# A change to a kernel

A Trainium2 kernel in Tile for eight cores. Each change is traced through the code before it is run; then its result is given, and at the end why.

## The inputs

From the reference program:

~~~python
D_MODEL = 1024
BATCH = 1
SEQ = 256
DEPTH = 2
NORM_EPS = 1e-6
CONV_WIDTH = 4
DN_HEADS = 4
DN_HEAD_DIM = 128
DN_WIDTH = DN_HEADS * DN_HEAD_DIM
DN_CHUNK = 64
MB_HEADS = 4
MB_HEAD_DIM = 128
MB_WIDTH = MB_HEADS * MB_HEAD_DIM
MB_BLOCK = 256
MB_TOP_K = 3
MB_QUERY_BLOCK = 16
MB_SCALE = MB_HEAD_DIM ** -0.5
ROPE_THETA = 500000.0
ROPE_DIMS = MB_HEAD_DIM // 4
LRU_WIDTH = 512
LRU_GROUPS = 8
LRU_GROUP_DIM = LRU_WIDTH // LRU_GROUPS
LRU_C = 8.0
N_BRANCH = 3
FFN_HIDDEN = -(-8 * D_MODEL // (3 * 256)) * 256
IN_SPLIT_WIDTHS = (DN_WIDTH, DN_WIDTH, DN_WIDTH, DN_WIDTH, DN_HEADS, DN_HEADS,
                   MB_WIDTH, MB_WIDTH, MB_WIDTH, LRU_WIDTH, LRU_WIDTH, N_BRANCH * D_MODEL)
IN_COLS = sum(IN_SPLIT_WIDTHS)
kernel_name = 'hybrid_deltanet_moba_rglru_block'
~~~

The reference program's inputs, by name, type and shape, before any split over the cores:

~~~text
x: bfloat16 [1, 256, 1024]
norm_mix: bfloat16 [2, 1024]
w_in: bfloat16 [2, 1024, 7688]
b_gate: bfloat16 [2, 3072]
dn_conv: bfloat16 [2, 4, 1536]
dn_a_log: bfloat16 [2, 4]
dn_dt_bias: bfloat16 [2, 4]
dn_norm: bfloat16 [2, 128]
dn_out: bfloat16 [2, 512, 1024]
mb_out: bfloat16 [2, 512, 1024]
lru_conv_w: bfloat16 [2, 4, 512]
lru_conv_b: bfloat16 [2, 512]
lru_w_r: bfloat16 [2, 8, 64, 64]
lru_b_r: bfloat16 [2, 512]
lru_w_i: bfloat16 [2, 8, 64, 64]
lru_b_i: bfloat16 [2, 512]
lru_lambda: bfloat16 [2, 512]
lru_out: bfloat16 [2, 512, 1024]
w_o: bfloat16 [2, 1024, 1024]
norm_ffn: bfloat16 [2, 1024]
ffn_in: bfloat16 [2, 1024, 5632]
ffn_down: bfloat16 [2, 2816, 1024]
norm_final: bfloat16 [1024]
~~~

## The kernel

This version passes the check below. Parts that the changes do not touch are left out, as marked.

~~~python
import math
import numpy as np
import ml_dtypes
import concourse.bass as bass
from concourse import mybir
BF = mybir.dt.bfloat16
F32 = mybir.dt.float32
I32 = mybir.dt.int32
A = mybir.AluOpType
F = mybir.ActivationFunctionType
AX = mybir.AxisListType
GROUP = [list(range(8))]
ALL = ("core_a", "core_b", "hbm")
T = 256
PRI = 400
TS = 260
HX = 130
EPS = 1e-6
LN_EXP = "natural_log_exp_and_others"
def input_shard_spec():
    return {
        "dn_a_log": (None, ("core_a", "core_b")),
# ... lines 23 to 40 left out
    later = p[None, :] > p[:, None]
# ... lines 42 to 61 left out
def kernel(tc, ins, outs):
# ... lines 63 to 70 left out
    NOSYNC = mybir.DependencyInfo(mybir.DependencyClass.NoSync, mybir.DependencyReason.DATA)
    with tc.sbuf_pool(name="w", bufs=1) as wp, tc.sbuf_pool(name="s", bufs=1) as sp, \
            tc.psum_pool(name="pp", bufs=1) as pp:
        def ps_pj():
            return pp.tile([128, 512], F32, name="pj", tag="pj", bufs=4)
        def ps_dn():
            return pp.tile([128, 512], F32, name="dn", tag="dn", bufs=4)
        last_mm = {}
        def after(i, j, why):
            tc.add_manual_dep(i.ins, j.ins.name, NOSYNC, reason=why)
        def mm(key, o, lhsT, rhs, start, stop, chain=False):
            i = nc.tensor.matmul(o, lhsT, rhs, start=start, stop=stop)
            prev = last_mm.get(id(key))
            if prev is not None and (start or chain):
                after(i, prev[1], "bank order")
            last_mm[id(key)] = (key, i)
            return i
        def group(key, o, pairs):
            n = len(pairs)
            for i, (l, r) in enumerate(pairs):
                mm(key, o, l, r, i == 0, i == n - 1)
        act = nc.scalar.activation
        ts = nc.vector.tensor_scalar
        stt = nc.vector.scalar_tensor_tensor
        tt = nc.vector.tensor_tensor
        def halves(a):
            return a.rearrange("p (h t) -> p h t", h=2)
        def warm(n, behind=None):
            p = ps_dn()
            for _ in range(n):
                i = mm(p, p[:], ones[:], junkw[:], True, True)
                if behind is not None:
                    after(i, behind, "idle")
        tanhs = []
        in_set = [None]
        def ln_exp_set(behind=None):
            if in_set[0] is None or tanhs:
                i = nc.scalar.preload_act_table_set(LN_EXP)
                for j in tanhs + ([behind] if behind is not None else []):
                    after(i, j, "table set")
                tanhs.clear()
                in_set[0] = i
            return in_set[0]
        def tanh_set(*behind):
            i = nc.scalar.preload_act_table_set("exp_and_others")
            for j in behind:
                after(i, j, "table set")
            tanhs.append(i)
            return i
        def act_after(pre, *a, **k):
            i = act(*a, **k)
            after(i, pre, "table set")
            return i
        def tanh(*a, **k):
            i = act(a[0], a[1], F.Tanh, **k)
            tanhs.append(i)
            return i
        x = ins["x"]
        pre = ln_exp_set()
        ones = wp.tile([128, 128], BF, name="ones")
        nc.vector.memset(ones[:], 1.0)
        junkw = wp.tile([128, 512], BF, name="junkw")
        nc.vector.memset(junkw[:], 1.0)
        warm(14)
        xt = sp.tile([128, 2, 1024], BF, name="xt", tag="xg")
        xsrc = x[0].rearrange("(h p) d -> p h d", p=128)
        cb = wp.tile([128, 1056], BF, name="cb")
        rowA = wp.tile([64, 128], BF, name="rowA")
        rowN = wp.tile([8, 128], BF, name="rowN")
        rowB = wp.tile([32, 128], BF, name="rowB")
        adt = wp.tile([1, 4], BF, name="adt")
# ... lines 142 to 152 left out
        ident = cb[:, 0:128]
# ... lines 154 to 158 left out
        cr = wp.tile([32, 512], F32, name="cr")
# ... lines 160 to 162 left out
        phase = [0]
        def load(o, i):
            if phase[0] == 0:
                dq.dma_start(out=o, in_=i)
            else:
                held[phase[0]].append((o, i))
        def release(n, behind):
            for o, i in held[n]:
                d = dq.dma_start(out=o, in_=i)
                tc.add_manual_dep(d.ins, behind.ins.name, mybir.DependencyInfo(
                    mybir.DependencyClass.Sync, mybir.DependencyReason.DATA), reason="loads behind an exchange")
        W = []
        K0, Q0, V0, LY0, LX0, Z0, MV0, MQ0, MK0, G0 = 0, 128, 256, 384, 448, 512, 576, 640, 768, 896
        for l in range(2):
            w = {}
            win = wp.tile([128, 8, 1280], BF, name=f"win{l}")
            wab = wp.tile([128, 8, 8], BF, name=f"wab{l}")
            src = ins["w_in"][l].rearrange("(k p) c -> p k c", p=128)
            def ld(c0, n, off):
                load(win[:, :, c0:c0 + n], src[:, :, bass.ds(off, n)])
            phase[0] = l
# ... lines 184 to 199 left out
            wri = wp.tile([128, 2, 64], BF, name=f"wri{l}")
            load(wri[64:128, 0, :], ins["lru_w_r"][l, 0])
            load(wri[64:128, 1, :], ins["lru_w_i"][l, 0])
            if l == 0:
# ... lines 204 to 207 left out
                load(rowB[25:27, 0:64], ins["dn_norm"][:, :])
# ... lines 209 to 220 left out
            if l == 0:
                xown = wp.tile([128, 2, 128], BF, name="xown")
                load(xown[:], x[0, :, bass.ds(pid * 128, 128)].rearrange("(h p) d -> p h d", p=128))
            phase[0] = 2 * l
            wout = wp.tile([128, 2, 8, 128], BF, name=f"wout{l}")
            load(wout[0:64, 1, :, :], ins["mb_out"][l].rearrange("(s p) d -> p s d", p=64))
            load(wout[64:128, 1, :, :], ins["lru_out"][l].rearrange("(s p) d -> p s d", p=64))
            load(wout[0:64, 0, :, :], ins["dn_out"][l].rearrange("(s p) d -> p s d", p=64))
            wo = wp.tile([128, 8, 128], BF, name=f"wo{l}")
            load(wo[:], ins["w_o"][l].rearrange("(k p) d -> p k d", p=128))
            wfi = wp.tile([128, 8, 704], BF, name=f"wfi{l}")
# ... lines 232 to 234 left out
            wfd = wp.tile([128, 3, 1024], BF, name=f"wfd{l}")
# ... lines 236 to 240 left out
        nf = wp.tile([128, 256], BF, name="nf")
        nfs = ins["norm_final"].rearrange("(f c) -> f c", f=4)
        load(nf[:], nfs.unsqueeze(0).to_broadcast([32, 4, 256]))
        epsc = wp.tile([128, 1], F32, name="epsc")
        nc.vector.memset(epsc[:], EPS)
        cf = wp.tile([128, 512], F32, name="cf")
        tri2 = cf[:, 0:256]
        onesf = cf[:, 128:256]
        strict = cf[:, 256:384]
        identf = cf[:, 384:512]
# ... lines 251 to 254 left out
        grpB = wp.tile([128, 128], F32, name="grpB")
        nc.gpsimd.tensor_copy(grpB[:], cb[:, 928:1056])
        lnh = wp.tile([128, 1], F32, name="lnh")
        nc.vector.memset(lnh[:], math.log(0.5))
        tiny = wp.tile([128, 1], F32, name="tiny")
        nc.vector.memset(tiny[:], 1.0e-30)
        powc = wp.tile([128, 4], F32, name="powc")
        nc.gpsimd.memset(powc[:, 0:2], 0.5)
        nc.gpsimd.memset(powc[:, 2:4], -0.5)
        cs = sp.tile([128, 3, TS], BF, name="cs", bufs=1)
        nc.gpsimd.memset(cs[:, :, 0:4], 0.0)
        lxs = sp.tile([128, TS], BF, name="lxs", bufs=1)
        nc.gpsimd.memset(lxs[:, 0:4], 0.0)
        xs = sp.tile([128, 2, 1024], BF, name="xs", tag="xn", bufs=1)
        st0 = wp.tile([128, 8], F32, name="st0")
        act_after(pre, xs[:, 0, :], xt[:, 0, :], F.Square, accum_out=st0[:, 0:1])
        stt(out=xs[:, 1, 0:512], in0=xt[:, 1, 0:512], scalar=1.0, in1=xt[:, 1, 0:512], op0=A.mult, op1=A.mult, accum_out=st0[:, 1:2])
# ... lines 272 to 279 left out
        colN = wp.tile([128, 8], F32, name="colN")
        colN_i = nc.vector.tensor_copy(colN[:], pca[:, 0:8])
        after(colN_i, xs_i, "tokens first")
        xw = sp.tile([128, 2, 8, HX], BF, name="xw")
# ... lines 284 to 293 left out
        colA = wp.tile([128, 64], F32, name="colA")
# ... lines 295 to 297 left out
        dtv = wp.tile([128, 2, 2], F32, name="dtv")
        nc.vector.memset(dtv[:], 0.0)
        nc.vector.tensor_copy(dtv[:, :, 0], pad[:, 2:4])
        nea = wp.tile([128, 2], F32, name="nea")
        act_after(pre, nea[:], pad[:, 0:2], F.Exp)
        ts(out=nea[:], in0=nea[:], scalar1=-1.0, scalar2=None, op0=A.mult)
        dc = wp.tile([128, 16], F32, name="dc")
        tl = wp.tile([128, 4], F32, name="tl")
# ... lines 306 to 308 left out
        ts(out=tl[:, 2:4], in0=colA[:, 32:34], scalar1=-1.0, scalar2=0.0, op0=A.mult, op1=A.max)
        tt(out=tl[:, 0:2], in0=tl[:, 0:2], in1=tl[:, 2:4], op=A.add)
        ts(out=dc[:, 4:6], in0=tl[:, 0:2], scalar1=4.0, scalar2=None, op0=A.mult)
        ts(out=dc[:, 6:8], in0=tl[:, 0:2], scalar1=-4.0, scalar2=None, op0=A.mult)
        for l in range(2):
            w = W[l]
            diag = wp.tile([128, 12, 128], BF, name=f"diag{l}")
# ... lines 316 to 322 left out
            wab2 = wp.tile([128, 8, 2], BF, name=f"wab2{l}")
            w.update(wab2=wab2)
        def wab_pick(l):
            srcab = W[l]["wab"][:].rearrange("p k (a h) -> p k a h", a=2)[:, :, :, bass.ds(head, 1)]
            i = nc.vector.tensor_copy(W[l]["wab2"][:, :, 0:1], srcab[:, :, 0, :])
            if l == 0:
                after(i, colN_i, "tokens first")
            ts(out=W[l]["wab2"][:, :, 1:2], in0=srcab[:, :, 1, :], scalar1=-1.0, scalar2=None, op0=A.mult)
        wab_pick(0)
        colB = wp.tile([128, 32], F32, name="colB")
        def setup_late():
# ... lines 334 to 339 left out
            for l in range(2):
                ldiag = wp.tile([128, 4, 64], BF, name=f"ldiag{l}")
# ... lines 342 to 345 left out
        xres = sp.tile([128, T], F32, name="xres")
        sel = wp.tile([128, 1024], BF, name="sel")
        def exchange(dst, src):
            with tc.collective(replica_groups=GROUP, shared_outs=[dst[:, 0], dst[:, 1]], sems=2) as cc:
                incs = [cc.remote_dma_broadcast_einops(dst[:, h], src[h], remote_sem=cc.sems[h], repeat="R p f -> S p R f") for h in range(2)]
                for h in range(2):
                    cc.wait_inc(cc.sems[h], incs[h], acquire=[dst[:, h]])
        xsend = []
        for i in range(3):
            t = wp.tile([128, 2, HX], BF, name=f"xsend{i}")
            nc.gpsimd.memset(t[:, :, 128:HX], 0.0)
            xsend.append(t)
        def send_half(h, xr, colw, xb):
            xsq = sp.tile([128, 128], BF, name="xsq", bufs=2)
            c = slice(h * 128, h * 128 + 128)
            act(xsq[:], xr[:, c], F.Square)
            pst = ps_dn()
            mm(pst, pst[:, 0:1], xsq[:], ones[:, 0:1], True, True)
            ts(out=xb[:, h, 0:128], in0=xr[:, c], scalar1=colw, scalar2=None, op0=A.mult)
            nc.vector.tensor_copy(xb[:, h, 128:129], pst[:, 0:1])
        red = [None]
        rb_mm = [None, None]
        def rstd_tiles():
            return sp.tile([128, 6], F32, name="rc", bufs=2), sp.tile([128, T], F32, name="rb")
        def rstd_half(h, xg, rc, rb):
            red[0] = nc.vector.tensor_reduce(out=rc[:, h:h + 1], in_=xg[:, h, :, 128], axis=AX.X, op=A.add)
            p = ln_exp_set()
            act_after(p, rc[:, 4 + h:5 + h], rc[:, h:h + 1], F.Ln, scale=1.0 / 1024, bias=epsc[:])
            act(rc[:, 2 + h:3 + h], rc[:, 4 + h:5 + h], F.Exp, scale=-0.5)
            dg = sp.tile([128, 128], F32, name="dg", bufs=2)
            ps = ps_dn()
            ts(out=dg[:], in0=identf, scalar1=rc[:, 2 + h:3 + h], scalar2=None, op0=A.mult)
            mm(ps, ps[:, 0:128], onesf, dg[:], True, True)
            rb_mm[1] = nc.vector.tensor_copy(rb[:, h * 128:h * 128 + 128], ps[:, 0:128])
        for l in range(2):
          with tc.manual_schedule(engines={nc.tensor.engine}):
# ... lines 382 to 387 left out
            def ab(b, k):
                mm(pab, pab[:, 2 * b:2 * b + 2], xw[:, b, k, 0:128], wab2[:, k, :], k == 0, k == 7)
# ... lines 390 to 396 left out
            else:
# ... lines 398 to 401 left out
                rc, rb = rstd_tiles()
                with tc.high_priority(offset=PRI):
                    for b in range(2):
                        rstd_half(b, xw, rc, rb)
                rcol = rc[:, 2:4]
                release(2, red[0])
            def evac_rb(o, p):
                if rb is None:
                    return act(o, p, F.Copy)
                return tt(out=o, in0=p, in1=rb[:], op=A.mult)
            evac_i = [None]
            def evac(b, ps, n, name):
                t = sp.tile([128, 384], BF, name=f"{name}{b}", tag=f"sv{b}", bufs=4)
                if b == 0:
                    nc.vector.tensor_copy(t[:, 0:n], ps[:, 0:n])
                else:
                    evac_i[0] = act(t[:, 0:n], ps[:, 0:n], F.Copy)
                return t
            def proj(p, o, c0, src, ks):
                for k in ks:
                    if len(src.shape) == 4:
                        mm(p, halves(o), win[:, k, c0:c0 + 128], src[:, :, k, 0:128], k == 0, k == 7)
                    else:
                        mm(p, o, win[:, k, c0:c0 + 128], src[:, k, :], k == 0, k == 7)
            H = slice(64, 128)
            L = slice(0, 64)
            ALLK = range(8)
            tk = sp.tile([128, 3, T], F32, name="tk", bufs=1)
            kq = sp.tile([128, 2, T], BF, name="kq", bufs=1)
            sqkq = sp.tile([128, 2, T], BF, name="sqkq", bufs=1)
            snd2 = sp.tile([128, T], BF, name="snd2", bufs=1)
            pv = ps_pj()
            proj(pv, pv[:, 0:T], V0, xw, ALLK)
            with tc.high_priority(offset=PRI):
                yab = sp.tile([128, 2, 2], F32, name="yab", bufs=1)
# ... lines 437 to 443 left out
                lab = sp.tile([128, 2, 2], F32, name="lab", bufs=1)
# ... lines 445 to 450 left out
                spl = sp.tile([128, 2, 2], F32, name="spl", bufs=1)
# ... lines 452 to 454 left out
                beta = sp.tile([128, 2], F32, name="beta", bufs=1)
                t_set = tanh_set(last_ln)
                act(beta[:], spl[:, :, 1], F.Exp, scale=-1.0)
                gcol = sp.tile([128, 2], F32, name="gcol", bufs=1)
# ... lines 459 to 461 left out
                gm = sp.tile([128, 3, 128], F32, name="gm", bufs=1)
# ... lines 463 to 481 left out
                ee = sp.tile([128, 384], F32, name="ee", bufs=1)
                after(act(ee[:], pe[:, 0:384], F.Exp), sq0, "keys first")
                ssk = sp.tile([128, 6], F32, name="ssk", bufs=1)
# ... lines 485 to 487 left out
                e16 = sp.tile([128, 2, 128], F32, name="e16", bufs=1)
                eof = sp.tile([128, 2, 128], F32, name="eof", bufs=1)
# ... lines 490 to 492 left out
                nud = sp.tile([128, 2, 128], BF, name="nud", bufs=1)
                nuo = sp.tile([128, 2, 128], BF, name="nuo", bufs=1)
                nld = sp.tile([128, 2, 128], BF, name="nld", bufs=1)
                nao = sp.tile([128, 2, 128], BF, name="nao", bufs=1)
                for b in range(2):
                    nud_i = stt(out=nud[:, b, :], in0=pks[b][:, 0:128], scalar=ssk[:, 4 + b:5 + b], in1=e16[:, b, :], op0=A.mult, op1=A.mult)
            if l:
                xn = sp.tile([128, 8, T], BF, name="xn", tag="xn", bufs=1)
# ... lines 501 to 510 left out
            vs = sp.tile([128, T], BF, name="vs", bufs=1)
            stt(out=vs[:], in0=tk[:, 2, :], scalar=1.0, in1=pv[:, T:2 * T], op0=A.add, op1=A.mult)
            evac_rb(lxs[:, 4:TS], plx[:, 0:T])
            with tc.high_priority(offset=PRI):
                nrm = sp.tile([128, 2], F32, name="nrm", bufs=1)
# ... lines 516 to 526 left out
                dpos = sp.tile([128, 2], F32, name="dpos", bufs=1)
# ... lines 528 to 569 left out
            qk = sp.tile([128, 2, T], BF, name="qk", bufs=1)
            act(qk[:].rearrange("p a t -> p (a t)"), pmq[:], F.Copy)
            group(plx, plx[H, T:2 * T], [(w["ldiag"][H, j, :], lxs[H, 1 + j:1 + j + T]) for j in range(4)])
            xc = sp.tile([128, T], BF, name="xc", bufs=1)
            act(xc[H, :], plx[H, T:2 * T], F.Identity, bias=colB[H, 17 + l:18 + l])
            gy = sp.tile([128, 2, T], F32, name="gy", bufs=1)
# ... lines 576 to 587 left out
            vb = sp.tile([128, 2, 128], BF, name="vb", bufs=1)
# ... lines 589 to 594 left out
            r2 = sp.tile([32, 2, T], F32, name="r2", bufs=1)
            nc.gpsimd.tensor_tensor(out=r2[:], in0=qk[0:32], in1=cosT.unsqueeze(1).to_broadcast([32, 2, T]), op=A.mult)
            r1 = sp.tile([32, 2, T], F32, name="r1", bufs=1)
# ... lines 598 to 614 left out
            tr = sp.tile([128, 2, T], F32, name="tr", bufs=1)
            tanh(tr[H, 0, :], pri[H, 0:T], scale=0.5, bias=dc[H, l:l + 1])
            tanh(tr[H, 1, :], pri[H, T:2 * T], scale=0.5, bias=dc[H, 2 + l:3 + l])
            la = sp.tile([128, 4, T], F32, name="la", bufs=1)
# ... lines 619 to 622 left out
            ui = sp.tile([128, T], F32, name="ui", bufs=1)
# ... lines 624 to 637 left out
            sm = sp.tile([128, 384], F32, name="sm", bufs=1)
            mx = sp.tile([128, 6], F32, name="mx", bufs=1)
            sc = 128 ** -0.5
            pn = sp.tile([128, 384], BF, name="pn", bufs=1)
# ... lines 642 to 663 left out
            zm = sp.tile([128, 2, 128], BF, name="zm", bufs=1)
            def zproj(b, ks):
                for k in ks:
                    mm(pzm, pzm[:, b * 128:(b + 1) * 128], xn[:, k, b * 128:(b + 1) * 128] if l else xn[:, b, k, 0:128], win[:, k, Z0:Z0 + 128], k == 0, k == 7)
# ... lines 668 to 670 left out
            tz = sp.tile([128, 2, 64], F32, name="tz", bufs=1)
            tanh(tz[:], zm[:, :, 0:64], scale=0.5)
            zg = sp.tile([128, 2, 64], F32, name="zg", bufs=1)
            stt(out=zg[:], in0=tz[:], scalar=1.0, in1=zm[:, :, 0:64], op0=A.add, op1=A.mult)
            m0 = sp.tile([128, 512], BF, name="m0", bufs=1)
            m1 = sp.tile([128, 256], BF, name="m1", bufs=1)
# ... lines 677 to 693 left out
            hs = sp.tile([128, T], F32, name="hs", bufs=1)
            nc.vector.tensor_tensor_scan(hs[H, :], la[H, 0, :], ui[H, :], 0.0, op0=A.mult, op1=A.add)
            stt(out=snd2[H, :], in0=gy[H, 0, :], scalar=0.5, in1=hs[H, :], op0=A.mult, op1=A.mult)
            tg = sp.tile([128, 3, T], BF, name="tg", bufs=1)
            pgs = {}
            def gate(b, ks=ALLK):
                if b not in pgs:
                    pgs[b] = ps_pj()
                proj(pgs[b], pgs[b][:, 0:T], G0 + 128 * b, xn, ks)
            with tc.high_priority(offset=PRI):
# ... lines 704 to 706 left out
                rv = sp.tile([128, 128], BF, name="rv", bufs=1)
                tt(out=rv[:], in0=vb[:, 1, :], in1=ps[:, 0:128], op=A.subtract)
            gate(1, range(4))
            with tc.high_priority(offset=PRI):
                ps2 = ps_dn()
                group(ps2, ps2[:, 0:128], [(t22, m1[:, 128:256])])
                mt = sp.tile([128, 128], BF, name="mt", bufs=1)
# ... lines 714 to 723 left out
            eq = sp.tile([128, 2], F32, name="eq", bufs=1)
            ts(out=eq[:], in0=psq[:, 0:2], scalar1=16.0 * 128 * EPS * 0.25, scalar2=16.0 * 128 * EPS * EPS, op0=A.mult, op1=A.add)
            ppt = ps_pj()[:].bitcast(BF)
            for i in range(3):
                nc.tensor.transpose(ppt[:, i * 128:(i + 1) * 128], pn[:, i * 128:(i + 1) * 128], ident)
            pT = sp.tile([128, 384], BF, name="pT", bufs=1)
# ... lines 730 to 734 left out
            with tc.high_priority(offset=PRI):
                ssq = sp.tile([128, 6], F32, name="ssq", bufs=1)
                jk = sp.tile([128, 2, 128], BF, name="jk", bufs=1)
                for b in range(2):
                    act(jk[:, b, :], po[:, b * 128:(b + 1) * 128], F.Square, accum_out=ssq[:, b:b + 1])
                stt(out=ssq[:, 2:4], in0=ssq[:, 0:2], scalar=1.0 / 128, in1=eq[:], op0=A.mult, op1=A.add)
                act_after(root_set, ssq[:, 2:4], ssq[:, 2:4], F.Ln)
                head_i = act(ssq[:, 4:6], ssq[:, 2:4], F.Exp, scale=-0.5)
                og = sp.tile([128, 2, 64], BF, name="og", bufs=1)
                for b in range(2):
                    stt(out=og[:, b, :], in0=po[:, b * 128:b * 128 + 64], scalar=ssq[:, 4 + b:5 + b], in1=zg[:, b, :], op0=A.mult, op1=A.mult)
            gate(2)
            with tc.high_priority(offset=PRI):
                pso = ps_dn()[:].bitcast(BF)
                for b in range(2):
                    nc.tensor.transpose(pso[0:64, b * 128:(b + 1) * 128], og[:, b, :], ident)
                snd = sp.tile([64, T], BF, name="snd", bufs=1)
                ts(out=snd[:], in0=pso[0:64, 0:T], scalar1=dc[0:64, 14 + l:15 + l], scalar2=None, op0=A.mult)
            if l == 0:
# ... lines 754 to 756 left out
                nc.vector.tensor_copy(xres[:], px[:, 0:256])
            gate(0)
            for b in (1, 2, 0):
                after(tanh(tg[:, b, :], pgs[b][:, 0:T], scale=0.5, bias=dc[:, 8 + 3 * l + b:9 + 3 * l + b]), head_i, "table set")
            ml = sp.tile([128, 8, T], BF, name="ml", tag="ml", bufs=1)
            dn8 = sp.tile([64, 8, T], BF, name="dn8", bufs=1)
            with tc.collective(replica_groups=GROUP, shared_outs=[ml[:], dn8[:]], sems=2) as cc:
                ra, rd = cc.sems
                inca = cc.remote_dma_broadcast_einops(ml[:], snd2[:], remote_sem=ra, repeat="R p f -> S p R f")
                incd = cc.remote_dma_broadcast_einops(dn8[:], snd[:], remote_sem=rd, repeat="R p f -> S p R f")
                cc.wait_inc(ra, inca, acquire=[ml[:]])
                cc.wait_inc(rd, incd, acquire=[dn8[:]])
            wout = w["wout"]
            mix = sp.tile([128, T], BF, name="mix", bufs=1)
            tmpm = sp.tile([128, T], BF, name="tmpm", bufs=2)
            pym = ps_pj()
            group(pym, pym[:, 0:T], [(wout[0:64, 1, s, :], ml[0:64, s, :]) for s in range(8)])
            stt(out=mix[:], in0=tg[:, 1, :], scalar=1.0, in1=pym[:, 0:T], op0=A.add, op1=A.mult)
            pyl = ps_pj()
            group(pyl, pyl[:, 0:T], [(wout[64:128, 1, s, :], ml[64:128, s, :]) for s in range(8)])
            stt(out=tmpm[:], in0=tg[:, 2, :], scalar=1.0, in1=pyl[:, 0:T], op0=A.add, op1=A.mult)
            tt(out=mix[:], in0=mix[:], in1=tmpm[:], op=A.add)
            tmpm = sp.tile([128, T], BF, name="tmpm", bufs=2)
            mixb = sp.tile([128, T], BF, name="mixb", bufs=1)
            mg = sp.tile([128, 2, 8, 128], BF, name="mg", tag="mg", bufs=1)
            pyds = [ps_pj(), ps_pj()]
            for h in range(2):
                c = slice(h * 128, h * 128 + 128)
                group(pyds[h], pyds[h][:, 0:128], [(wout[0:64, 0, s, :], dn8[:, s, c]) for s in range(8)])
            for h in range(2):
                c = slice(h * 128, h * 128 + 128)
                stt(out=tmpm[:, c], in0=tg[:, 0, c], scalar=1.0, in1=pyds[h][:, 0:128], op0=A.add, op1=A.mult)
                mixi = tt(out=mixb[:, c], in0=mix[:, c], in1=tmpm[:, c], op=A.add)
            warm(10)
            if l == 0:
                after(nc.vector.memset(sel[:], 0.0), mixi, "later")
                ts(out=sel[:, bass.ds(pid * 128, 128)], in0=ident, scalar1=2.0, scalar2=None, op0=A.mult)
                for i in range(12):
                    c0 = 8 + 8 * (i // 4) + 4 + i % 4
                    after(ts(out=W[1]["diag"][:, i, :], in0=ident, scalar1=colA[:, c0:c0 + 1], scalar2=None, op0=A.mult), mixi, "later")
                for i in range(4):
                    after(ts(out=W[1]["ldiag"][64:128, i, :], in0=cb[64:128, 64:128], scalar1=colB[64:128, 13 + i:14 + i], scalar2=None, op0=A.mult), mixi, "later")
# ... lines 799 to 801 left out
            xm = sp.tile([128, T], F32, name="xm")
            for h in range(2):
                group(pwos[h], pwos[h][:, 0:128], [(w["wo"][:, k, :], mg[:, h, k, :]) for k in range(8)])
            for h in range(2):
                c = slice(h * 128, h * 128 + 128)
                stt(out=xm[:, c], in0=pwos[h][:, 0:128], scalar=0.5, in1=xres[:, c], op0=A.mult, op1=A.add)
                send_half(h, xm, colB[:, l:l + 1], xsend[l])
            pds = [ps_pj() for _ in range(4)]
            def toks(a, i):
                return a[:, i // 2 * 128:i // 2 * 128 + 128]
            def split(a):
                return a.rearrange("p (S h a) -> p h S a", h=2, a=16)
            def merged(a):
                return a.rearrange("p (h S a) -> p h S a", h=2, a=16)
            if l:
                xhi = sp.tile([128, T], BF, name="xhi", bufs=1)
                nc.gpsimd.tensor_copy(merged(xhi[:]), split(xm[:]))
                xlo = sp.tile([128, T], BF, name="xlo", bufs=1)
                nc.gpsimd.tensor_tensor(out=merged(xlo[:]), in0=split(xm[:]), in1=merged(xhi[:]), op=A.subtract)
                for i in range(4):
                    mm(pds[i], pds[i][:], toks(xhi[:], i), sel[:, i % 2 * 512:i % 2 * 512 + 512], True, False)
                for i in range(4):
                    mm(pds[i], pds[i][:], toks(xlo[:], i), sel[:, i % 2 * 512:i % 2 * 512 + 512], False, False)
            warm(1 if l else 9)
            xg = sp.tile([128, 2, 8, HX], BF, name="xg", tag="xg")
            exchange(xg, [xsend[l][:, 0], xsend[l][:, 1]])
            pfs = []
            ms = (128, 128, 96)
            def ffn_in(j, i, ks):
                m = ms[j]
                if ks[0] == 0:
                    pfs.append(ps_dn())
                p = pfs[2 * j + i]
                for k in ks:
                    mm(p, halves(p[0:m, 0:T]), w["wfi"][:, k, i * 352 + j * 128:i * 352 + j * 128 + m], xg[:, :, k, 0:128], k == 0, k == 7)
            pfs.append(ps_dn())
            for h in range(2):
                group(pfs[0], pfs[0][:, h * 128:h * 128 + 128], [(w["wfi"][:, k, 0:128], xg[:, h, k, 0:128]) for k in range(8)])
            rc, rf = rstd_tiles()
            with tc.high_priority(offset=PRI):
                rstd_half(0, xg, rc, rf)
            ffn_in(0, 1, range(2))
            with tc.high_priority(offset=PRI):
                rstd_half(1, xg, rc, rf)
            if l == 0:
                release(1, red[0])
            ffn_in(0, 1, range(2, 8))
            at = sp.tile([128, 3, T], BF, name="at", bufs=1)
            wfd = w["wfd"]
            part = sp.tile([128, 8 * T], BF, name="part", tag="xn", bufs=1)
# ... lines 852 to 854 left out
            for j, m in enumerate(ms):
                yy = sp.tile([128, 2, T], F32, name="yy", bufs=2)
                tf = sp.tile([128, T], F32, name="tf", bufs=2)
# ... lines 858 to 867 left out
                else:
                    stt(out=at[0:m, j, :], in0=tf[0:m], scalar=1.0, in1=yy[0:m, 1, :], op0=A.add, op1=A.mult)
            def down(j, i):
                m = ms[j]
                if l:
                    mm(pds[i], pds[i][:], toks(at[0:m, j, :], i), wfd[0:m, j, i % 2 * 512:i % 2 * 512 + 512], False, j == 2)
                    return
                for q in range(4):
                    sl = i % 2 * 4 + q
                    mm(pds[i], pds[i][:, q * 128:(q + 1) * 128], wfd[0:m, j, sl * 128:(sl + 1) * 128], at[0:m, j, i // 2 * 128:i // 2 * 128 + 128], j == 0 and q == 0, j == 2 and q == 3, True)
            for j in range(2):
                for i in range(4):
                    down(j, i)
            for i in range(4):
                down(2, i)
                if i % 2 == 0:
                    nc.vector.tensor_copy(part[:, i * 512:(i + 1) * 512], pds[i][:])
                else:
                    act(part[:, i * 512:(i + 1) * 512], pds[i][:], F.Copy)
            warm(8)
            if l == 0:
                rec = sp.tile([128, 2, 8, 128], BF, name="rec", tag="ml", bufs=1)
                with tc.collective(replica_groups=GROUP, shared_outs=[rec[:, 0], rec[:, 1]], sems=2) as cc:
                    incs = [cc.remote_dma_broadcast_einops(rec[:, h], part[:, h * 1024:(h + 1) * 1024].rearrange("p (s f) -> p s f", s=8),
                                                           remote_sem=cc.sems[h], rearrange="R p S f -> S p R f") for h in range(2)]
                    for h in range(2):
                        cc.wait_inc(cc.sems[h], incs[h], acquire=[rec[:, h]])
                psums = [ps_pj(), ps_pj()]
                xres = sp.tile([128, T], F32, name="xres")
                for h in range(2):
                    group(psums[h], psums[h][:, 0:128], [(ident, rec[:, h, s, :]) for s in range(8)])
                for h in range(2):
                    c = slice(h * 128, h * 128 + 128)
                    stt(out=xres[:, c], in0=psums[h][:, 0:128], scalar=0.5, in1=xm[:, c], op0=A.mult, op1=A.add)
                    send_half(h, xres, colB[:, 2:3], xsend[2])
                warm(8)
                xw = sp.tile([128, 2, 8, HX], BF, name="xw")
                exchange(xw, [xsend[2][:, 0], xsend[2][:, 1]])
            else:
                rec = sp.tile([128, 8, T], BF, name="rec", tag="ml", bufs=1)
                with tc.collective(replica_groups=GROUP, shared_outs=[rec[0:64], rec[64:128]], sems=2) as cc:
                    incs = [cc.remote_dma_broadcast_einops(rec[h * 64:h * 64 + 64], part[:, h * 1024:(h + 1) * 1024], remote_sem=cc.sems[h],
                                                           rearrange="R (S a) (f1 f2) -> S (a f1) R f2", sizes={"f1": 4, "a": 16}) for h in range(2)]
                    for h in range(2):
                        cc.wait_inc(cc.sems[h], incs[h], acquire=[rec[h * 64:h * 64 + 64]])
                psum = ps_pj()
                group(psum, psum[:, 0:T], [(ident, rec[:, s, :]) for s in range(8)])
                ssq = sp.tile([128, 2], F32, name="ssf", bufs=1)
                junk2 = sp.tile([128, T], F32, name="junk2", bufs=1)
# ... lines 917 to 921 left out
                fin = sp.tile([128, T], BF, name="fin", bufs=1)
                nc.vector.scalar_tensor_tensor(out=fin[:], in0=psum[:, 0:T], scalar=ssq[:, 1:2], in1=nf[:], op0=A.mult, op1=A.mult)
                fg = sp.tile([128, 8, T], BF, name="fg", tag="mg", bufs=1)
                ov = out.rearrange("b (R q) (f1 f2) -> b (q f1) R f2", q=32, f1=4)
                with tc.collective(replica_groups=GROUP, shared_outs=[fg[0:64], fg[64:128]], sems=2) as cc:
# ... lines 927 to 930 left out
                    for hh in range(2):
                        cc.wait_inc(cc.sems[hh], incs[hh], acquire=[fg[hh * 64:hh * 64 + 64]])
                for hh in range(2):
                    (nc.sync if hh == 0 else nc.scalar).dma_start(out=ov[0, hh * 64:hh * 64 + 64], in_=fg[hh * 64:hh * 64 + 64, :, :])
~~~

## The check

Each version is built for the chip and then run in the instruction-level simulator with its race detector on. The run must end, and the outputs must be finite and agree with the reference within bounds. A version can fail by a data race, a semaphore race, a deadlock, NaN or inf, wrong values, a read of memory that it has not written, or a refusal by the build. The simulator fills memory that was never written with NaN and refuses most reads of bytes that still belong to an earlier tile. Tile gives a tile its slot at its first write; tiles of one tag take their slots in the order in which the code first writes them, while other ready work may be reordered; a deadlock over slots is found when the kernel is built. The race detector takes semaphore waits and drains, with what follows from them, as order. Queue order serves between TensorE's matmuls and transposes, except in the row-tile case below; on another engine it does not order a compute instruction's write after an earlier compute instruction's read, whatever the distance. It also counts as data races, when nothing orders them, two engines on one PSUM bank and 32-partition quadrant, reads included; two matmuls from different row tiles of one tiling mode into one bank and quadrant; and two Pool instructions in which different Q7 cores both read or both write the same 16 partitions, the cores being counted from each operand's start partition. A wait on an engine's compute instruction covers its earlier compute instructions. Most reads of SBUF or PSUM bytes last written under another tensor's name are refused, padding included.

## Change 1, to the kernel above

~~~diff
--- before.py
+++ after.py
@@ -205,7 +205,7 @@
                 load(rowB[9:17, 64:128], ins["lru_conv_w"].rearrange("l j p -> (l j) p"))
                 for c, nm in ((17, "lru_conv_b"), (19, "lru_b_r"), (21, "lru_b_i")):
                     load(rowB[c:c + 2, 64:128], ins[nm][:, :])
-                load(rowB[25:27, 0:64], ins["dn_norm"][:, :])
+                load(rowB[25:27, :].rearrange("l (h c) -> l h c", h=2), ins["dn_norm"][:, :].unsqueeze(1).to_broadcast([2, 2, 64]))
                 load(rowB[0:2, :], ins["norm_ffn"][:, bass.ds(pid * 128, 128)])
                 load(rowB[2:3, :], ins["norm_mix"][1:2, bass.ds(pid * 128, 128)])
                 load(rowB[3:9, :], ins["b_gate"].rearrange("l (b c) -> (l b) c", b=3)[:, bass.ds(pid * 128, 128)])
@@ -225,7 +225,8 @@
             wout = wp.tile([128, 2, 8, 128], BF, name=f"wout{l}")
             load(wout[0:64, 1, :, :], ins["mb_out"][l].rearrange("(s p) d -> p s d", p=64))
             load(wout[64:128, 1, :, :], ins["lru_out"][l].rearrange("(s p) d -> p s d", p=64))
-            load(wout[0:64, 0, :, :], ins["dn_out"][l].rearrange("(s p) d -> p s d", p=64))
+            for h in range(2):
+                load(wout[h * 64:h * 64 + 64, 0, :, :], ins["dn_out"][l].rearrange("(s p) d -> p s d", p=64))
             wo = wp.tile([128, 8, 128], BF, name=f"wo{l}")
             load(wo[:], ins["w_o"][l].rearrange("(k p) d -> p k d", p=128))
             wfi = wp.tile([128, 8, 704], BF, name=f"wfi{l}")
@@ -355,28 +356,32 @@
             t = wp.tile([128, 2, HX], BF, name=f"xsend{i}")
             nc.gpsimd.memset(t[:, :, 128:HX], 0.0)
             xsend.append(t)
-        def send_half(h, xr, colw, xb):
-            xsq = sp.tile([128, 128], BF, name="xsq", bufs=2)
-            c = slice(h * 128, h * 128 + 128)
-            act(xsq[:], xr[:, c], F.Square)
+        def send(xr, colw, xb):
             pst = ps_dn()
-            mm(pst, pst[:, 0:1], xsq[:], ones[:, 0:1], True, True)
-            ts(out=xb[:, h, 0:128], in0=xr[:, c], scalar1=colw, scalar2=None, op0=A.mult)
-            nc.vector.tensor_copy(xb[:, h, 128:129], pst[:, 0:1])
+            xsq = sp.tile([128, T], BF, name="xsq", bufs=1)
+            for h in range(2):
+                c = slice(h * 128, h * 128 + 128)
+                ts(out=xb[:, h, 0:128], in0=xr[:, c], scalar1=colw, scalar2=None, op0=A.mult)
+                act(xsq[:, c], xr[:, c], F.Square)
+            for h in range(2):
+                mm(pst, pst[:, h:h + 1], xsq[:, h * 128:h * 128 + 128], ones[:, 0:1], True, True)
+            nc.vector.tensor_copy(xb[:, 1, 128:130], pst[:, 0:2])
         red = [None]
         rb_mm = [None, None]
-        def rstd_tiles():
-            return sp.tile([128, 6], F32, name="rc", bufs=2), sp.tile([128, T], F32, name="rb")
-        def rstd_half(h, xg, rc, rb):
-            red[0] = nc.vector.tensor_reduce(out=rc[:, h:h + 1], in_=xg[:, h, :, 128], axis=AX.X, op=A.add)
+        def rstd(xg):
+            rc = sp.tile([128, 6], F32, name="rc", bufs=2)
+            rb = sp.tile([128, T], F32, name="rb")
+            red[0] = nc.vector.tensor_reduce(out=rc[:, 0:2], in_=xg[:, 1, :, 128:130].rearrange("p r c -> p c r"), axis=AX.X, op=A.add)
             p = ln_exp_set()
-            act_after(p, rc[:, 4 + h:5 + h], rc[:, h:h + 1], F.Ln, scale=1.0 / 1024, bias=epsc[:])
-            act(rc[:, 2 + h:3 + h], rc[:, 4 + h:5 + h], F.Exp, scale=-0.5)
-            dg = sp.tile([128, 128], F32, name="dg", bufs=2)
-            ps = ps_dn()
-            ts(out=dg[:], in0=identf, scalar1=rc[:, 2 + h:3 + h], scalar2=None, op0=A.mult)
-            mm(ps, ps[:, 0:128], onesf, dg[:], True, True)
-            rb_mm[1] = nc.vector.tensor_copy(rb[:, h * 128:h * 128 + 128], ps[:, 0:128])
+            act_after(p, rc[:, 4:6], rc[:, 0:2], F.Ln, scale=1.0 / 1024, bias=epsc[:])
+            act(rc[:, 2:4], rc[:, 4:6], F.Exp, scale=-0.5)
+            dg = sp.tile([128, 2, 128], F32, name="dg", bufs=1)
+            for h in range(2):
+                ps = ps_dn()
+                ts(out=dg[:, h, :], in0=identf, scalar1=rc[:, 2 + h:3 + h], scalar2=None, op0=A.mult)
+                mm(ps, ps[:, 0:128], onesf, dg[:, h, :], True, True)
+                rb_mm[1] = nc.vector.tensor_copy(rb[:, h * 128:h * 128 + 128], ps[:, 0:128])
+            return rc, rb
         for l in range(2):
           with tc.manual_schedule(engines={nc.tensor.engine}):
             w = W[l]
@@ -385,6 +390,7 @@
             wab2 = w["wab2"]
             pab = ps_dn()
             pk = ps_dn()
+            pv = ps_pj()
             def ab(b, k):
                 mm(pab, pab[:, 2 * b:2 * b + 2], xw[:, b, k, 0:128], wab2[:, k, :], k == 0, k == 7)
             if l == 0:
@@ -399,10 +405,13 @@
                     for k in range(8):
                         ab(b, k)
                     group(pk, pk[:, b * 128:b * 128 + 128], [(win[:, k, K0:K0 + 128], xw[:, b, k, 0:128]) for k in range(8)])
-                rc, rb = rstd_tiles()
-                with tc.high_priority(offset=PRI):
-                    for b in range(2):
-                        rstd_half(b, xw, rc, rb)
+                    if b == 0:
+                        group(pv, pv[:, 0:128], [(win[:, k, V0:V0 + 128], xw[:, 0, k, 0:128]) for k in range(8)])
+                for k in range(8):
+                    if k == 4:
+                        with tc.high_priority(offset=PRI):
+                            rc, rb = rstd(xw)
+                    mm(pv, pv[:, 128:256], win[:, k, V0:V0 + 128], xw[:, 1, k, 0:128], k == 0, k == 7)
                 rcol = rc[:, 2:4]
                 release(2, red[0])
             def evac_rb(o, p):
@@ -430,8 +439,8 @@
             kq = sp.tile([128, 2, T], BF, name="kq", bufs=1)
             sqkq = sp.tile([128, 2, T], BF, name="sqkq", bufs=1)
             snd2 = sp.tile([128, T], BF, name="snd2", bufs=1)
-            pv = ps_pj()
-            proj(pv, pv[:, 0:T], V0, xw, ALLK)
+            if l == 0:
+                proj(pv, pv[:, 0:T], V0, xw, ALLK)
             with tc.high_priority(offset=PRI):
                 yab = sp.tile([128, 2, 2], F32, name="yab", bufs=1)
                 if l:
@@ -723,6 +732,18 @@
                 mm(psq, psq[:, b:b + 1], sqkq[:, 1, b * 128:(b + 1) * 128], ones[:, 0:1], True, True)
             eq = sp.tile([128, 2], F32, name="eq", bufs=1)
             ts(out=eq[:], in0=psq[:, 0:2], scalar1=16.0 * 128 * EPS * 0.25, scalar2=16.0 * 128 * EPS * EPS, op0=A.mult, op1=A.add)
+            with tc.high_priority(offset=PRI):
+                ssq = sp.tile([128, 6], F32, name="ssq", bufs=1)
+                jk = sp.tile([128, 2, 128], BF, name="jk", bufs=1)
+                for b in range(2):
+                    stt(out=jk[:, b, :], in0=po[:, b * 128:(b + 1) * 128], scalar=1.0, in1=po[:, b * 128:(b + 1) * 128], op0=A.mult, op1=A.mult, accum_out=ssq[:, b:b + 1])
+                stt(out=ssq[:, 2:4], in0=ssq[:, 0:2], scalar=1.0 / 128, in1=eq[:], op0=A.mult, op1=A.add)
+                act_after(root_set, ssq[:, 2:4], ssq[:, 2:4], F.Ln)
+                head_i = act(ssq[:, 4:6], ssq[:, 2:4], F.Exp, scale=-0.5)
+                og = sp.tile([128, 2, 64], BF, name="og", bufs=1)
+                for b in range(2):
+                    stt(out=og[:, b, :], in0=po[:, b * 128:b * 128 + 64], scalar=ssq[:, 4 + b:5 + b], in1=zg[:, b, :], op0=A.mult, op1=A.mult)
+            gate(2)
             ppt = ps_pj()[:].bitcast(BF)
             for i in range(3):
                 nc.tensor.transpose(ppt[:, i * 128:(i + 1) * 128], pn[:, i * 128:(i + 1) * 128], ident)
@@ -733,69 +754,57 @@
             group(pov, pov[0:64, 128:256], [(zm[:, 0, 64:128], pT[:, 0:128]), (zm[:, 1, 64:128], pT[:, 128:256])])
             act(snd2[0:64, :], pov[0:64, 0:256], F.Copy)
             with tc.high_priority(offset=PRI):
-                ssq = sp.tile([128, 6], F32, name="ssq", bufs=1)
-                jk = sp.tile([128, 2, 128], BF, name="jk", bufs=1)
-                for b in range(2):
-                    act(jk[:, b, :], po[:, b * 128:(b + 1) * 128], F.Square, accum_out=ssq[:, b:b + 1])
-                stt(out=ssq[:, 2:4], in0=ssq[:, 0:2], scalar=1.0 / 128, in1=eq[:], op0=A.mult, op1=A.add)
-                act_after(root_set, ssq[:, 2:4], ssq[:, 2:4], F.Ln)
-                head_i = act(ssq[:, 4:6], ssq[:, 2:4], F.Exp, scale=-0.5)
-                og = sp.tile([128, 2, 64], BF, name="og", bufs=1)
-                for b in range(2):
-                    stt(out=og[:, b, :], in0=po[:, b * 128:b * 128 + 64], scalar=ssq[:, 4 + b:5 + b], in1=zg[:, b, :], op0=A.mult, op1=A.mult)
-            gate(2)
-            with tc.high_priority(offset=PRI):
                 pso = ps_dn()[:].bitcast(BF)
                 for b in range(2):
-                    nc.tensor.transpose(pso[0:64, b * 128:(b + 1) * 128], og[:, b, :], ident)
-                snd = sp.tile([64, T], BF, name="snd", bufs=1)
-                ts(out=snd[:], in0=pso[0:64, 0:T], scalar1=dc[0:64, 14 + l:15 + l], scalar2=None, op0=A.mult)
+                    nc.tensor.transpose(pso[b * 64:b * 64 + 64, 0:128], og[:, b, :], ident)
+                snd = sp.tile([128, 128], BF, name="snd", bufs=1)
+                ts(out=snd[:], in0=pso[:, 0:128], scalar1=dc[:, 14 + l:15 + l], scalar2=None, op0=A.mult)
             if l == 0:
                 px = ps_dn()[:].bitcast(BF)
                 for hh in range(2):
                     nc.tensor.transpose(px[:, hh * 128:hh * 128 + 128], xown[:, hh, :], ident)
-                nc.vector.tensor_copy(xres[:], px[:, 0:256])
             gate(0)
-            for b in (1, 2, 0):
+            for b in (1, 0, 2):
                 after(tanh(tg[:, b, :], pgs[b][:, 0:T], scale=0.5, bias=dc[:, 8 + 3 * l + b:9 + 3 * l + b]), head_i, "table set")
             ml = sp.tile([128, 8, T], BF, name="ml", tag="ml", bufs=1)
-            dn8 = sp.tile([64, 8, T], BF, name="dn8", bufs=1)
-            with tc.collective(replica_groups=GROUP, shared_outs=[ml[:], dn8[:]], sems=2) as cc:
-                ra, rd = cc.sems
-                inca = cc.remote_dma_broadcast_einops(ml[:], snd2[:], remote_sem=ra, repeat="R p f -> S p R f")
-                incd = cc.remote_dma_broadcast_einops(dn8[:], snd[:], remote_sem=rd, repeat="R p f -> S p R f")
-                cc.wait_inc(ra, inca, acquire=[ml[:]])
-                cc.wait_inc(rd, incd, acquire=[dn8[:]])
+            dn8 = sp.tile([128, 8, 128], BF, name="dn8", bufs=1)
+            with tc.collective(replica_groups=GROUP, shared_outs=[ml[L], dn8[:], ml[H]], sems=3) as cc:
+                pairs = ((ml[L], snd2[L, :]), (dn8[:], snd[:]), (ml[H], snd2[H, :]))
+                incs = [cc.remote_dma_broadcast_einops(d, q, remote_sem=cc.sems[i], repeat="R p f -> S p R f") for i, (d, q) in enumerate(pairs)]
+                for i, (d, q) in enumerate(pairs):
+                    cc.wait_inc(cc.sems[i], incs[i], acquire=[d])
+            if l == 0:
+                after(nc.vector.tensor_copy(xres[:], px[:, 0:256]), head_i, "later")
             wout = w["wout"]
             mix = sp.tile([128, T], BF, name="mix", bufs=1)
             tmpm = sp.tile([128, T], BF, name="tmpm", bufs=2)
-            pym = ps_pj()
-            group(pym, pym[:, 0:T], [(wout[0:64, 1, s, :], ml[0:64, s, :]) for s in range(8)])
+            pym = ps_dn()
+            group(pym, pym[:, 0:T], [(wout[L, 1, s, :], ml[L, s, :]) for s in range(8)])
             stt(out=mix[:], in0=tg[:, 1, :], scalar=1.0, in1=pym[:, 0:T], op0=A.add, op1=A.mult)
-            pyl = ps_pj()
-            group(pyl, pyl[:, 0:T], [(wout[64:128, 1, s, :], ml[64:128, s, :]) for s in range(8)])
-            stt(out=tmpm[:], in0=tg[:, 2, :], scalar=1.0, in1=pyl[:, 0:T], op0=A.add, op1=A.mult)
+            pyds = [ps_dn(), ps_pj()]
+            for s in range(8):
+                for h in range(2):
+                    q = slice(h * 64, h * 64 + 64)
+                    mm(pyds[h], pyds[h][:, 0:128], wout[q, 0, s, :], dn8[q, s, :], s == 0, s == 7)
+            for h in range(2):
+                c = slice(h * 128, h * 128 + 128)
+                stt(out=tmpm[:, c], in0=tg[:, 0, c], scalar=1.0, in1=pyds[h][:, 0:128], op0=A.add, op1=A.mult)
             tt(out=mix[:], in0=mix[:], in1=tmpm[:], op=A.add)
             tmpm = sp.tile([128, T], BF, name="tmpm", bufs=2)
             mixb = sp.tile([128, T], BF, name="mixb", bufs=1)
             mg = sp.tile([128, 2, 8, 128], BF, name="mg", tag="mg", bufs=1)
-            pyds = [ps_pj(), ps_pj()]
+            pyls = [ps_pj(), ps_pj()]
             for h in range(2):
                 c = slice(h * 128, h * 128 + 128)
-                group(pyds[h], pyds[h][:, 0:128], [(wout[0:64, 0, s, :], dn8[:, s, c]) for s in range(8)])
+                group(pyls[h], pyls[h][:, 0:128], [(wout[H, 1, s, :], ml[H, s, c]) for s in range(8)])
             for h in range(2):
                 c = slice(h * 128, h * 128 + 128)
-                stt(out=tmpm[:, c], in0=tg[:, 0, c], scalar=1.0, in1=pyds[h][:, 0:128], op0=A.add, op1=A.mult)
+                stt(out=tmpm[:, c], in0=tg[:, 2, c], scalar=1.0, in1=pyls[h][:, 0:128], op0=A.add, op1=A.mult)
                 mixi = tt(out=mixb[:, c], in0=mix[:, c], in1=tmpm[:, c], op=A.add)
-            warm(10)
+            warm(7)
             if l == 0:
                 after(nc.vector.memset(sel[:], 0.0), mixi, "later")
                 ts(out=sel[:, bass.ds(pid * 128, 128)], in0=ident, scalar1=2.0, scalar2=None, op0=A.mult)
-                for i in range(12):
-                    c0 = 8 + 8 * (i // 4) + 4 + i % 4
-                    after(ts(out=W[1]["diag"][:, i, :], in0=ident, scalar1=colA[:, c0:c0 + 1], scalar2=None, op0=A.mult), mixi, "later")
-                for i in range(4):
-                    after(ts(out=W[1]["ldiag"][64:128, i, :], in0=cb[64:128, 64:128], scalar1=colB[64:128, 13 + i:14 + i], scalar2=None, op0=A.mult), mixi, "later")
                 wab_pick(1)
             exchange(mg, [mixb[:, 0:128], mixb[:, 128:256]])
             pwos = [ps_pj(), ps_pj()]
@@ -805,7 +814,7 @@
             for h in range(2):
                 c = slice(h * 128, h * 128 + 128)
                 stt(out=xm[:, c], in0=pwos[h][:, 0:128], scalar=0.5, in1=xres[:, c], op0=A.mult, op1=A.add)
-                send_half(h, xm, colB[:, l:l + 1], xsend[l])
+            send(xm, colB[:, l:l + 1], xsend[l])
             pds = [ps_pj() for _ in range(4)]
             def toks(a, i):
                 return a[:, i // 2 * 128:i // 2 * 128 + 128]
@@ -816,13 +825,9 @@
             if l:
                 xhi = sp.tile([128, T], BF, name="xhi", bufs=1)
                 nc.gpsimd.tensor_copy(merged(xhi[:]), split(xm[:]))
-                xlo = sp.tile([128, T], BF, name="xlo", bufs=1)
-                nc.gpsimd.tensor_tensor(out=merged(xlo[:]), in0=split(xm[:]), in1=merged(xhi[:]), op=A.subtract)
                 for i in range(4):
                     mm(pds[i], pds[i][:], toks(xhi[:], i), sel[:, i % 2 * 512:i % 2 * 512 + 512], True, False)
-                for i in range(4):
-                    mm(pds[i], pds[i][:], toks(xlo[:], i), sel[:, i % 2 * 512:i % 2 * 512 + 512], False, False)
-            warm(1 if l else 9)
+            warm(1 if l else 4)
             xg = sp.tile([128, 2, 8, HX], BF, name="xg", tag="xg")
             exchange(xg, [xsend[l][:, 0], xsend[l][:, 1]])
             pfs = []
@@ -834,18 +839,17 @@
                 p = pfs[2 * j + i]
                 for k in ks:
                     mm(p, halves(p[0:m, 0:T]), w["wfi"][:, k, i * 352 + j * 128:i * 352 + j * 128 + m], xg[:, :, k, 0:128], k == 0, k == 7)
-            pfs.append(ps_dn())
-            for h in range(2):
-                group(pfs[0], pfs[0][:, h * 128:h * 128 + 128], [(w["wfi"][:, k, 0:128], xg[:, h, k, 0:128]) for k in range(8)])
-            rc, rf = rstd_tiles()
-            with tc.high_priority(offset=PRI):
-                rstd_half(0, xg, rc, rf)
-            ffn_in(0, 1, range(2))
-            with tc.high_priority(offset=PRI):
-                rstd_half(1, xg, rc, rf)
+            pfs += [ps_dn(), ps_dn()]
+            for h in range(2):
+                for i in range(2):
+                    group(pfs[i], pfs[i][:, h * 128:h * 128 + 128], [(w["wfi"][:, k, i * 352:i * 352 + 128], xg[:, h, k, 0:128]) for k in range(8)])
+            with tc.high_priority(offset=PRI):
+                rc, rf = rstd(xg)
             if l == 0:
                 release(1, red[0])
-            ffn_in(0, 1, range(2, 8))
+                for i in (0, 1, 2, 3, 8, 9, 10, 11):
+                    c0 = 8 + 8 * (i // 4) + 4 + i % 4
+                    after(nc.gpsimd.tensor_scalar(out=W[1]["diag"][:, i, :], in0=ident, scalar1=colA[:, c0:c0 + 1], scalar2=1.0, op0=A.mult, op1=A.mult), red[0], "later")
             at = sp.tile([128, 3, T], BF, name="at", bufs=1)
             wfd = w["wfd"]
             part = sp.tile([128, 8 * T], BF, name="part", tag="xn", bufs=1)
@@ -875,16 +879,17 @@
                 for q in range(4):
                     sl = i % 2 * 4 + q
                     mm(pds[i], pds[i][:, q * 128:(q + 1) * 128], wfd[0:m, j, sl * 128:(sl + 1) * 128], at[0:m, j, i // 2 * 128:i // 2 * 128 + 128], j == 0 and q == 0, j == 2 and q == 3, True)
-            for j in range(2):
-                for i in range(4):
-                    down(j, i)
             for i in range(4):
-                down(2, i)
-                if i % 2 == 0:
-                    nc.vector.tensor_copy(part[:, i * 512:(i + 1) * 512], pds[i][:])
-                else:
-                    act(part[:, i * 512:(i + 1) * 512], pds[i][:], F.Copy)
-            warm(8)
+                down(0, i)
+            for h in range(2):
+                for j in (1, 2):
+                    for i in (2 * h, 2 * h + 1):
+                        down(j, i)
+                i = 2 * h
+                nc.vector.tensor_copy(part[:, i * 512:(i + 1) * 512], pds[i][:])
+                i += 1
+                act(part[:, i * 512:(i + 1) * 512], pds[i][:], F.Copy)
+            warm(6)
             if l == 0:
                 rec = sp.tile([128, 2, 8, 128], BF, name="rec", tag="ml", bufs=1)
                 with tc.collective(replica_groups=GROUP, shared_outs=[rec[:, 0], rec[:, 1]], sems=2) as cc:
@@ -899,10 +904,15 @@
                 for h in range(2):
                     c = slice(h * 128, h * 128 + 128)
                     stt(out=xres[:, c], in0=psums[h][:, 0:128], scalar=0.5, in1=xm[:, c], op0=A.mult, op1=A.add)
-                    send_half(h, xres, colB[:, 2:3], xsend[2])
-                warm(8)
+                send(xres, colB[:, 2:3], xsend[2])
+                warm(4)
                 xw = sp.tile([128, 2, 8, HX], BF, name="xw")
                 exchange(xw, [xsend[2][:, 0], xsend[2][:, 1]])
+                for i in range(4, 8):
+                    c0 = 8 + 8 * (i // 4) + 4 + i % 4
+                    nc.gpsimd.tensor_scalar(out=W[1]["diag"][:, i, :], in0=ident, scalar1=colA[:, c0:c0 + 1], scalar2=1.0, op0=A.mult, op1=A.mult)
+                for i in range(4):
+                    nc.gpsimd.tensor_scalar(out=W[1]["ldiag"][64:128, i, :], in0=cb[64:128, 64:128], scalar1=colB[64:128, 13 + i:14 + i], scalar2=1.0, op0=A.mult, op1=A.mult)
             else:
                 rec = sp.tile([128, 8, T], BF, name="rec", tag="ml", bufs=1)
                 with tc.collective(replica_groups=GROUP, shared_outs=[rec[0:64], rec[64:128]], sems=2) as cc:
~~~

### Trace

1. The hunks in order.
- `rowB[25:27, :]`: `dn_norm` is loaded twice side by side.
- `wout[:, 0]`: `dn_out` is loaded on both partition halves.
- `send` replaces `send_half`: one `pst` bank (tag dn), `xsq` with one buffer, both sums in `xb[:, 1, 128:130]`.
- `rstd` replaces `rstd_tiles` and `rstd_half`: `rc`, `rb`, and `dg` as `[128, 2, 128]`.
- `pv` is named earlier, and its layer-1 groups move before and around `rstd`.
- The `ssq`, `jk`, `og` block and `gate(2)` move before `ppt`; the squares go from ScalarE to VectorE.
- `snd` becomes `[128, 128]`; `dn8` becomes `[128, 8, 128]`; the collective has three semaphores; the `xres` copy moves.
- `pym` and `pyds[0]` move to tag dn, `pyds[1]` takes the other row half, and `pyl` is split into the two `pyls`.
- `diag` and `ldiag` of layer 1 move from VectorE to GpSimd.
- `xlo` goes, the FFN groups and `down` are reordered, and warm counts shrink.

2. Loads. The destination `rowB[25:27, :]` split as `l (h c) -> l h c` is [2, 2, 64], and the source is broadcast to the same shape. A DMA source may repeat. `wout[0:64, 0]` and `wout[64:128, 0]` are separate loads, so each row has one writer. `setup_late`, which fills `dc[:, 14:16]`, is partly left out. Whether it already fills partitions 64 to 127 is not visible and is not guessed at.

3. Are the two statistics columns written before they travel? `nc.gpsimd.memset(t[:, :, 128:HX], 0.0)` covers columns 128 and 129 of both halves. `send` then overwrites `xb[:, 1, 128:130]` from `pst[:, 0:2]`. Half 0 carries zeros and half 1 carries both sums. `rstd` reads `xg[:, 1, :, 128:130]` rearranged to [128, 2, 8] and reduces to `rc[:, 0:2]`. Column 0 belongs to h=0 and column 1 to h=1. The matmuls into `pst` both have start set; the second clears bits but not column 0's data, and nothing accumulates there later. The count agrees.

4. `dg[:, h, :]` feeds two `ps_dn` tiles, each copied to its own half of `rb`. In layer 1 the trip k=4 of the `pv` loop traces `rstd(xw)`. It needs only `xw[:, 1]`, which the preceding trips already read, and no result of trips 4 to 7. PE order therefore makes no cycle. The first `pv` group (columns 0:128) ends before the second starts, so the second's clear loses no sum.

5. Moved head block, first new line: `stt(out=jk[:, b, :], in0=po[...], scalar=1.0, in1=po[...], ..., accum_out=ssq[:, b:b + 1])`. Is this legal if `po` is in PSUM? The Trainium skill's PSUM page allows a VectorE instruction at most one tensor input from PSUM, the second being read as zeros without an error. The line that makes `po` is left out, although its name fits the PSUM tiles. On silicon `ssq[:, 0:2]` would then be 0 and `og` wrongly scaled. Whether the builder refuses this or the simulator models it is not shown. This stays an open risk.

6. Slots of tag pj around `gate(2)`: the order is now pgs[1], psq, pgs[2], ppt, pov, pgs[0] with four buffers. The release of pgs[1] comes from the `tg[:, 1]` tanh. That one waits for `head_i`, whose inputs `po` and `eq` precede it. pgs[0] is no input of it, so no cycle appears. `pyds[1]` and the two `pyls` follow the releases of `ppt`, `pov` and the gates.

7. Transposes: `pso[b * 64:b * 64 + 64, 0:128]` from `og[:, b, :]` gives 64 rows by 128 columns, b=0 in quadrants 0 and 1, b=1 in quadrants 2 and 3. They are disjoint. `snd` is [128, 128] and fills `dn8[:, s, :]` on every core.

8. Row tiles: for s=0 to 7, `pyds[0]` takes rows 0:64 and `pyds[1]` rows 64:128. They could run at once, but `pyds = [ps_dn(), ps_pj()]` are two live tiles in two banks. `pym` uses only L rows and `pyls` only H rows, each in its own bank. The three-way collective has one semaphore, one source slice and one acquired slice per pair; `ml[L]` and `ml[H]` are disjoint. This closes.

9. `down`: all four `down(0, i)` run first; then for h=0, j=1 and 2 on i=0 and 1, then the copies; h=1 likewise on i=2 and 3. In layer 0 only j=0, q=0 has start, and the other q overwrite cleared bits. In layer 1 the `xhi` matmul holds the start and j=2 the stop. Dropping `xlo` rounds the residual to bf16 once, about one part in 500, comparable with the bf16 `part` it joins.

10. `diag` on GpSimd: `nc.gpsimd.tensor_scalar(out=W[1]["diag"][:, i, :], in0=ident, scalar1=colA[...], scalar2=1.0, ...)` has SBUF operands only. Indices 0-3 and 8-11 are written in the first hunk, 4-7 in the later one, so all 12 are covered before layer 1 reads them. All start at partition 0, so core 4 reads `ident` on partitions 64 to 79.

11. `ldiag` on GpSimd: `out=W[1]["ldiag"][64:128, i, :], in0=cb[64:128, 64:128], scalar1=colB[64:128, ...]`. Which cores read these partitions? The check counts cores from each operand's start partition. With start 64, core 0 takes 64 to 79, core 1 80 to 95, core 2 96 to 111, core 3 112 to 127. `ident = cb[:, 0:128]` overlaps `cb[64:128, 64:128]` in exactly columns 64 to 127. So diag i=7 has core 4 reading `cb[64:80, 64:128]`, and ldiag i=0 has core 0 reading the same bytes. Middle and last trips (i=2, i=3) repeat this.

12. Is there a wait between them? The pair shares only reads of `cb`, and the outputs are different tensors, so no dependency asks for a semaphore. No `after` is attached to these two loops. The skill's GPSIMD page says that consecutive Pool instructions are no barrier between Q7 cores. In the replaced code these ran on VectorE through `ts`, where the rule does not apply. No printed line orders them, so the pair meets the check's definition of a race: different Q7 cores both reading the same 16 partitions.

13. Weighing. The `ldiag` reads against the `diag` reads are unordered on every schedule, and their lines are fully printed. The `stt` with two `po` inputs is the second risk, possibly a refusal by the build or wrong values, but it rests on a line left out. The remaining accesses close. The forecast is a data race on the Pool engine, found when the layer-1 `ldiag` instructions run beside `diag`.

Verdict before the run: it fails with a data race (chance of passing: 24 in 100).

### Result

The version was refused by the build.

~~~text
AssertionError: scalar_tensor_tensor: in0 and in1 cannot both be in PSUM; an instruction reads at most one non-scalar input from PSUM (copy one to SBUF first)
~~~

## Trying a fix

Step 5 found it. The refusal's `in0` and `in1` are the two `po[:, b * 128:(b + 1) * 128]` operands of the moved `stt` that writes `jk`, so `po` is in PSUM. One operand must be copied to SBUF; no other printed `stt` or `tt` pairs two PSUM tiles.

~~~diff
--- before.py
+++ after.py
@@ -736,6 +736,8 @@
                 ssq = sp.tile([128, 6], F32, name="ssq", bufs=1)
                 jk = sp.tile([128, 2, 128], BF, name="jk", bufs=1)
-                for b in range(2):
-                    stt(out=jk[:, b, :], in0=po[:, b * 128:(b + 1) * 128], scalar=1.0, in1=po[:, b * 128:(b + 1) * 128], op0=A.mult, op1=A.mult, accum_out=ssq[:, b:b + 1])
+                posb = sp.tile([128, 2, 128], F32, name="posb", bufs=1)
+                for b in range(2):
+                    nc.vector.tensor_copy(posb[:, b, :], po[:, b * 128:(b + 1) * 128])
+                    stt(out=jk[:, b, :], in0=po[:, b * 128:(b + 1) * 128], scalar=1.0, in1=posb[:, b, :], op0=A.mult, op1=A.mult, accum_out=ssq[:, b:b + 1])
                 stt(out=ssq[:, 2:4], in0=ssq[:, 0:2], scalar=1.0 / 128, in1=eq[:], op0=A.mult, op1=A.add)
                 act_after(root_set, ssq[:, 2:4], ssq[:, 2:4], F.Ln)
~~~

Each `stt` now has one PSUM and one SBUF input, and the float32 copy keeps the squares' precision. `posb` adds 1024 bytes per partition, while `dn8` gave back 2048 and `xlo` 512, so space should hold. The refusal came before any run, so the Pool reads of `cb` in steps 11 and 12 remain untested. They may now show as a data race, which keeps the chance low. Chance of passing: 30 in 100.

The patched version passed the check.

The run confirms that one PSUM and one SBUF input satisfy the rule; the patched version was not run on a chip. The patch cures the fault and keeps the squares on VectorE. It gives up 1024 bytes per partition and adds two copies. "One operand must be copied to SBUF" holds only for squares on VectorE: `act(..., F.Square, ...)` reads `po` once. The Pool race that the forecast feared was not reported.

## Why change 1 failed

The rule that decides is the limit on a VectorE instruction: at most one tensor input from PSUM. The Trainium skill's PSUM page gives it, and the builder enforces it for `scalar_tensor_tensor`. Before the change `act(jk[:, b, :], po[:, b * 128:(b + 1) * 128], F.Square, accum_out=...)` squared on ScalarE with one tensor input, so the rule did not apply.

On a chip. The build refuses this version, so no program exists and nothing reaches a chip.

The trace in hindsight. Step 5 quoted the right line and the right rule, then left it open because the line that makes `po` is not printed. The printed code points to PSUM without deciding it; the refusal settles it. It was also right that nothing printed said whether the build would refuse the line. But the check counts both a refusal by the build and wrong values as failures, so the risk deserved more weight than step 13 gave it.

Step 13 ranked wrongly: a build refusal comes before any race, because no simulation starts. Its race is not borne out either. Step 12 went from `ident` and `cb[64:128, 64:128]` sharing only reads to "No printed line orders them", and assumed that no wait stands between the two GpSimd loops; "unordered on every schedule" in step 13 rests on the same assumption. The patched version keeps every layer-1 `diag` and `ldiag` line on GpSimd, and no race was reported; what ordered or exempted the pair is not printed.

To carry over. When a change gives a VectorE instruction two tensor inputs, check that they are not both in PSUM. One PSUM tensor named as both in0 and in1 counts as two inputs; a pointer scalar does not count. A refusal by the build ranks ahead of any race that only a run can show.
